# A change to a kernel

A Trainium2 kernel in raw Bass. Each change is traced through the code before it is run; then its result is given, and at the end why.

## The inputs

From the reference program:

~~~python
D_MODEL = 1024
BATCH = 1
SEQ = 256
DEPTH = 1
HEAD_DIM = 64
MOBA_HEADS = 8
MOBA_WIDTH = MOBA_HEADS * HEAD_DIM
MOBA_BLOCK = 256
MOBA_TOPK = 3
MOBA_Q_CHUNK = 16
DIFF_HEADS = 4
DIFF_QK_DIM = HEAD_DIM
DIFF_V_DIM = 2 * HEAD_DIM
DIFF_WIDTH = DIFF_HEADS * DIFF_V_DIM
MIX_WIDTH = MOBA_WIDTH + DIFF_WIDTH
IN_SPLITS = (MOBA_WIDTH, MOBA_WIDTH, MOBA_WIDTH,
             DIFF_HEADS * 2 * DIFF_QK_DIM, DIFF_HEADS * 2 * DIFF_QK_DIM, DIFF_WIDTH)
IN_COLS = sum(IN_SPLITS)
ATTN_Q_BLOCK = 128
ROPE_THETA = 10000.0
EPS = 1e-6
NEG_INF = -1e30
PEER_HEADS = 8
PEER_NKEYS = 128
PEER_EXPERTS = PEER_NKEYS * PEER_NKEYS
PEER_DK = 256
PEER_HALF = PEER_DK // 2
PEER_TOPK = 16
PEER_TOK_CHUNK = 128
MEM_LEN = 256
N_BRANCH = 3
MIX_W = D_MODEL // 2
CONV_K = 3
SB_HEADS = 8
SB_HEAD_DIM = MIX_W // SB_HEADS
SB_BLOCK = 128
RET_HEADS = 4
RET_HEAD_DIM = MIX_W // RET_HEADS
RET_CHUNK = 128
XA_HEADS = 4
XA_HEAD_DIM = D_MODEL // XA_HEADS
D_FF = 4 * D_MODEL
ROPE_BASE = 10000.0
def setup_inputs(seed=0):
    out = dict(first_inputs(seed))
    for name, value in second_inputs(seed + 1).items():
        if name != "x":
            out[name + "_2"] = value
    return out
def setup_inputs(seed=0):
    import zlib
    import numpy as np
    out = dict(_drawn_inputs(seed))
    spreads = {}
    factors = {'attn_norm': 3.49,
     'q_norm_moba': 6.968,
     'k_norm_moba': 8.0,
     'q_norm_diff': 8.0,
     'k_norm_diff': 8.0,
     'lambda_k1': 183.936,
     'lambda_q2': 7.039,
     'lambda_k2': 8.0,
     'moba_out_gain': 7.491,
     'diff_out_gain': 8.0,
     'ffn_norm': 8.0,
     'norm_mix_g_2': 3.257,
     'b_gate_2': 8.0,
     'conv_b_2': 7.764,
     'ret_norm_g_2': 8.0,
     'norm_xa_g_2': 8.0,
     'norm_mem_g_2': 8.0,
     'norm_mlp_g_2': 16.607,
     'final_g_2': 21.632,
     'lambda_q1': 64.0}
    for name, (base, spread) in spreads.items():
        noise = np.random.default_rng([zlib.crc32(name.encode()), seed]).standard_normal(out[name].shape)
        drawn = base * np.exp(spread * noise) if base else spread * noise
        out[name] = __import__('jax').numpy.asarray(drawn.astype(out[name].dtype))
    for name, factor in factors.items():
        out[name] = (out[name] * factor).astype(out[name].dtype)
    return out
~~~

## The kernel

This version passes the check below. Parts that the changes do not touch are left out, as marked.

~~~python
from contextlib import ExitStack
import numpy as np
import concourse.bass as bass
from concourse import mybir
F32 = mybir.dt.float32
F32R = mybir.dt.float32r
U32 = mybir.dt.uint32
ALU = mybir.AluOpType
ACT = mybir.ActivationFunctionType
AX = mybir.AxisListType.X
P = 128
D = 1024
KT = D // P
T = 256
TT = T // P
# ... lines 16 to 21 left out
SC = 384
# ... lines 23 to 29 left out
CHUNK_AT = [16 * (h - AHEAD_HEADS) + at for h in range(AHEAD_HEADS, PEER_H) for at in (3, 7)]
SUB_AT = {16 * (h - AHEAD_HEADS) + 11: h for h in range(AHEAD_HEADS, PEER_H)}
CHUNK_AT += [CHUNK_AT[-1] + 9 + 4 * i for i in range(12)]
HI_AT = {at - 10: i for i, at in enumerate(CHUNK_AT) if at >= 10}
LOW_AT = {max(at - 2, 8): i for i, at in enumerate(CHUNK_AT)}
# ... lines 35 to 37 left out
MIX_AT = [MIX_TURNED + 12 + 2 * i for i in range(4)]
DIAGS = 8
# ... lines 40 to 48 left out
STREAM = [("w_in", 24), ("xk", 4), ("w_out", 8), ("query", 16), ("xv0", 4), ("xv1", 4), ("xk_late", 4),
          ("in_nat", 20), ("in_sqk", 8), ("in_conv", 12), ("in_gate", 24), ("branch", 12), ("w_o", 8),
          ("xq", 8), ("xo", 8), ("mlp_up", 32), ("mlp_down", 32)]
FIRST = {}
N_CHUNKS = 0
for _name, _n in STREAM:
    FIRST[_name] = N_CHUNKS
# ... lines 56 to 77 left out
MOVED = ("w_in", "w_out", "xv0", "xv1", "in_nat", "w_o", "xo", "mlp_down")
BEFORE = {"ffn": "w_out", "mix": "xk_late", "xa": "w_o", "mlp": "xo", "final": "mlp_down"}
HALVES = {"mix": [(0, 0), (1, 0), (0, 1), (1, 1)]}
for _name in ("ffn", "xa", "mlp", "final"):
    HALVES[_name] = [(0, 0), (0, 1), (1, 0), (1, 1)]
NORMS = ["attn", "mem", "ffn", "mix", "xa", "mlp", "final"]
UNSCALED = ("attn", "ffn", "xa", "mlp")
# ... lines 85 to 87 left out
def keys_done(step):
    return sum(n for at, n in KEY_PIECES.items() if at < step)
def plan():
    order = []
    def add(key, chunk=None):
        order.append((key, chunk))
    def norm(name):
        for g in range(4):
            add((name, "hT", g))
# ... lines 97 to 101 left out
    def transposed(name, n, first):
        for c in range(n):
            add((name, c), first + 2 * c + 1)
    norm("attn")
# ... lines 106 to 108 left out
    for step in range(12 + 4):
# ... lines 110 to 112 left out
        if step in KEY_PIECES:
            add(None, FIRST["xk"] + keys_done(step + 1) // KT - 1)
# ... lines 115 to 120 left out
        if step == 1:
            norm("mem")
# ... lines 123 to 136 left out
    norm("ffn")
# ... lines 138 to 143 left out
        for key, chunk in values(n):
# ... lines 145 to 187 left out
    norm("xa")
    transposed("xq", 4, FIRST["xq"])
    for h in range(4):
        add(("xs", h))
    for h in range(5):
        if h < 4:
            add(("xpT", h))
        if h > 0:
# ... lines 196 to 202 stand in the diff
        if key is None:
            last = chunk
            continue
        last = chunk if chunk is not None else last
        results += chunk is None and key[0] != "y"
        if key[0] == "y":
            bank = 4 + 2 * key[1] + key[2]
        else:
            among = key[0] in ("query", "sub", "xv", "xk_late") or key in (("mixh", 0, 0), ("mixh", 0, 1), ("in_nat", 0, 0))
            first = key[0] == "w_in" or key[:2] == ("attn", "hT")
# ... lines 213 to 245 left out
def split_order():
    keys = []
    for name in ("attn", "mem", "mixT", "ffn", "mix", "reT", "sbT", "xa", "xo_h", "mlp"):
        if name == "mix":
            keys += [("mixh", t, q) for t in range(TT) for q in range(2)]
        elif name in NORMS:
            keys += [(name, "hT", g) for g in range(4)]
# ... lines 253 to 255 left out
def build(nc, x_in, mem_in, stream, sub_keys, experts, ffn_rows, c1_in, c2_in, c3_in, fg_in, out):
    at = plan()
    with ExitStack() as ctx:
        sems = {}
        def S(name):
            if name not in sems:
                sems[name] = ctx.enter_context(nc.semaphore(name))
            return sems[name]
        start = -(-nc.sbuf_base // 256) * 256
        place = [0]
        def tensor_at(name, shape, dtype, off):
            return nc.alloc_sbuf_tensor_at(name, [P] + shape, dtype, offset=start + 4 * off)
        def tensor(name, shape, dtype=F32):
            off = place[0]
            place[0] += -(-int(np.prod(shape)) // 8) * 8
            assert start + 4 * place[0] <= nc.sbuf_usable_end
            return tensor_at(name, shape, dtype, off)
        ring = tensor("ring", [RING, CHUNK])
# ... lines 274 to 281 stand in the diff
        diag_mem = tensor("diag", [DIAGS * P])
        stat = tensor("stat", [448])
        c1 = tensor("c1", [N_C1])
        late_rows = tensor_at("late_rows", [2 * KT * T], F32, hT_at)
        first_hT = tensor_at("first_hT", [2, KT, T], F32R, arena_at + 2048)
        conv_hl = tensor_at("conv_hl", [2, 4, T], F32R, arena_at + 23424)
        sb_hl = tensor_at("stick_hl", [2, 4, T], F32R, arena_at + 21376)
        re_hl = tensor_at("ret_hl", [2, 4, T], F32R, arena_at + 14848)
        hid_hl = tensor_at("hidden_hl", [2, 32, T], F32R, arena_at + 16384)
        banks = [ctx.enter_context(nc.psum_tensor(f"bank{b}", [P, 512], F32)) for b in range(8)]
        slot_loaded = [S(f"slot_loaded{s}") for s in range(RING)]
        bank_evacuated = [S(f"bank_evacuated{b}") for b in range(8)]
        chunk_done, result_done = S("chunk_done"), S("result_done")
        def A(off, n):
            return arena[:, off:off + n]
# ... lines 297 to 311 left out
        def w_part(mem, c, cols=slice(0, CHUNK)):
# ... lines 313 to 315 left out
        hT = [(hT_hi[:, k, :], hT_lo[:, k, :]) for k in range(KT)]
        hT_1 = [(first_hT[:, 0, k, :], first_hT[:, 1, k, :]) for k in range(KT)]
        hT_of = {m: hT_1 if m == "ffn" else hT for m in NORMS}
# ... lines 319 to 339 left out
        head_step = [banks[POWER_BANK][:, 16 * g:16 * g + 16] for g in range(4)]
# ... lines 341 to 373 left out
        gate = A(25472, 6144).rearrange("p (n k t) -> p n k t", n=3, k=KT)
        o_stick, o_ret, rsq = tiles(A(11776, 1024)), tiles(A(12800, 1024)), A(13824, 1024)
        brT = [conv_hl, sb_hl, re_hl]
        merge = A(0, 2048).rearrange("p (k t) -> p k t", k=KT)
        c3_parts = [(11264, 0, 512), (16896, 512, 1920), (31616, 2432, 256)]
        o_c3 = {k: A(a + o - first, n) for k, (o, n) in C3.items()
                for a, first, w in c3_parts if first <= o < first + w}
        r_mu, r_ss, r_rs = stats(8), stats(8), stats(8)
        xn2 = tiles(A(0, 2048))
        mkT = A(8192, 2048).rearrange("p (j t) -> p j t", j=8)
        mv = tiles(A(10240, 2048))
        xqT = A(12288, 2048).rearrange("p (j t) -> p j t", j=8)
        xp = A(14336, 2048).rearrange("p (h t n) -> p h t n", h=4, t=TT)
# ... lines 387 to 394 stand in the diff
            bank, uses = at[key][0]
            if uses:
                pe.wait_ge(bank_evacuated[bank], uses)
            return banks[bank]
        def take(eng, key):
            (bank, _), chunk, results, _ = at[key]
            if key[0] == "y":
                eng.wait_ge(S("y_done"), 2 * key[1] + key[2] + 1)
            elif chunk is None:
                eng.wait_ge(result_done, results)
            else:
                eng.wait_ge(chunk_done, chunk + 1)
            return banks[bank]
        def evac_sem(key):
            return bank_evacuated[at[key][0][0]]
        def wait_evacuated(eng, key):
            bank, uses = at[key][0]
            eng.wait_ge(bank_evacuated[bank], uses + 1)
# ... lines 413 to 427 left out
            def link(self, ins):
                self.mark(ins)
                self.sync()
        split_at = split_order()
        def nat_keys(name):
            if name == "y":
                return [(("y", t, half), t, slice(512 * half, 512 * half + 512))
                        for t in range(TT) for half in range(2)]
            return [((name, n, t), t, slice(512 * n, 512 * n + 512)) for n in range(2) for t in range(TT)]
        ADDED = {"ffn": "w_out", "mix": "y", "xa": "w_o", "mlp": "xo", "final": "mlp_down"}
# ... lines 438 to 458 left out
        def _(pe):
            def weight(c, cols):
                return w_part(w_hi_mem, c, cols), w_part(w_lo_mem, c, cols)
            def wait_weight(c):
                pe.wait_ge(S("lo_made"), c + 1)
# ... lines 464 to 467 left out
            def natural(name, kc, n, lhs, first, ready=None):
                out_t = [open_bank(pe, (name, n, t)) for t in range(TT)]
                def pair(i, t):
                    for kk in range(2):
                        k = 2 * i + kk
                        mm = product(out_t[t][:, :], [part[:, t * P:(t + 1) * P] for part in lhs(k)],
                                     weight(first + n * kc + i, slice(kk * 512, (kk + 1) * 512)),
                                     k == 0, k == 2 * kc - 1)
                    return mm
                tail = RING if at[(name, n, 0)][1] is None else 0
                for i in range(kc - tail):
# ... lines 479 to 481 left out
                    for t in range(TT):
                        mm = pair(i, t)
                    mm.then_inc(chunk_done, 1)
                if tail:
                    for i in range(kc - tail, kc):
                        wait_weight(first + n * kc + i)
                        mm = pair(i, 0)
                    mm.then_inc(result_done, 1)
                    for i in range(kc - tail, kc):
                        pair(i, 1).then_inc(chunk_done, 1)
            def transposed_into(out_, c, ready, rhs):
                for k in range(KT):
                    if ready and k % 2 == 0:
                        ready(k // 2)
                    mm = product(out_, weight(c, slice(k * P, (k + 1) * P)), rhs(k), k == 0, k == KT - 1)
                mm.then_inc(chunk_done, 1)
            def transposed(name, pair, ready=None, rhs=lambda k: hT[k]):
                bank = open_bank(pe, (name, pair))
                for j in range(2):
                    c = FIRST[name] + 2 * pair + j
                    wait_weight(c)
                    transposed_into(bank[:, j * T:(j + 1) * T], c, ready if j == 0 else None, rhs)
            def keep_busy(bank, n):
                for _ in range(n):
                    pe.matmul(bank[:, 0:T], ident, ident.unsqueeze(1).to_broadcast([P, 2, P]), start=True, stop=True)
            def turn(key, parts, busy=0, ready=None):
                bank = open_bank(pe, key)
# ... lines 509 to 511 left out
                for i, part in enumerate(parts):
                    mm = pe.transpose(bank[:, i * P:(i + 1) * P], part, ident)
                mm.then_inc(result_done, 1)
            def norm(name, src):
                four = [open_bank(pe, (name, "hT", g)) for g in range(4)]
                for t in range(TT):
                    if name == "attn":
                        pe.wait_ge(S(f"x_loaded{t}"), 16)
                    elif name in UNSCALED:
                        for key, tile, _ in nat_keys(ADDED[name]):
                            if tile == t:
                                wait_evacuated(pe, key)
                    else:
                        pe.wait_ge(S("xn_ready"), 2 * scaled_seq[name] + t + 1)
                    for g in range(4):
                        for i in range(2):
                            k = 2 * g + i
                            mm = pe.transpose(four[g][:, i * T + t * P:i * T + (t + 1) * P],
                                              src[:, t, k * P:(k + 1) * P], ident)
                        if t == TT - 1:
                            mm.then_inc(result_done, 1)
            def normed(name):
                return lambda g: wait_evacuated(pe, (name, "hT", g))
            def h_(k):
                return hT[k]
# ... lines 537 to 539 left out
            norm("attn", xs)
            for n in range(6):
                natural("w_in", 4, n, h_, FIRST["w_in"], normed("attn") if n == 0 else None)
# ... lines 543 to 548 left out
            def score(m, busy=0):
                q, k = (0, 1) if m < 8 else (2, 3)
                pair, r = m % 8 // 2, 64 * (m % 2)
                bank = open_bank(pe, ("score", m))
# ... lines 553 to 557 left out
                pe.matmul(bank[:, P:SC], qkT[q][r:r + 64, pair, P:T], qkT[k][r:r + 64, pair, 0:T],
# ... lines 559 to 563 left out
            def attend(key, probs, v, w):
                bank = open_bank(pe, key)
# ... lines 566 to 573 left out
            def memory(piece):
                i, k = piece // KT, piece % KT
                c = FIRST["xk"] + i
                if i % 2 == 0 and k == 0:
                    xk_banks[i // 2] = open_bank(pe, ("xk", i // 2))
                if k == 0:
                    wait_weight(c)
                mm = product(xk_banks[i // 2][:, i % 2 * T:(i % 2 + 1) * T], weight(c, slice(k * P, (k + 1) * P)),
                             hT[k], k == 0, k == KT - 1)
                if k == KT - 1:
                    mm.then_inc(chunk_done, 1)
            for step in range(16):
# ... lines 586 to 590 left out
                if step == 1:
                    norm("mem", memn)
                    turn_heads(TURN_ORDER[4:6])
                if step in KEY_PIECES:
                    if keys_done(step) == 0:
                        for g in range(4):
                            normed("mem")(g)
# ... lines 598 to 610 left out
            def out_pair(i, t):
                n, g = OUT_CHUNKS[i]
                for kk in range(2):
                    k = 2 * g + kk
                    mm = product(out_banks[n, t][:, :], [part[:, t * P:(t + 1) * P] for part in hT_1[k]],
                                 weight(FIRST["w_out"] + i, slice(kk * 512, (kk + 1) * 512)),
                                 k == 4, k == 3)
                return mm
            turn_mix(0)
            out_banks = {(n, t): open_bank(pe, ("w_out", n, t)) for n in range(2) for t in range(TT)}
            keep_busy(out_banks[0, 0], 4)
            for i in range(6):
# ... lines 623 to 627 left out
                for t in range(TT):
                    mm = out_pair(i, t)
                mm.then_inc(chunk_done, 1)
            for i in range(6, 8):
                wait_weight(FIRST["w_out"] + i)
                mm = out_pair(i, 0)
            mm.then_inc(result_done, 1)
            for i in range(6, 8):
                out_pair(i, 1).then_inc(chunk_done, 1)
            norm("ffn", xs)
            pe.wait_ge(S("subk_loaded"), 16)
            def sub_scores(h):
                wait_evacuated(pe, ("query", h))
                bank = open_bank(pe, ("sub", h))
                for t in range(TT):
                    for w in range(2):
                        i = 2 * t + w
                        mm = pe.matmul(bank[:, i * P:(i + 1) * P], queryT[:, h % 2, w, t * P:(t + 1) * P],
                                       subk[:, 2 * h + w, :], start=True, stop=True)
                mm.then_inc(result_done, 1)
            for kind, h in QUERY_ORDER:
                if kind == "query":
                    transposed("query", h, normed("ffn") if h == 0 else None, h_1)
                else:
                    sub_scores(h)
            def value_chunk(i, xv_banks):
                wait_weight(FIRST["xv0"] + i)
                for tile in range(TT):
                    for kk in range(2):
                        k = 2 * (i % 4) + kk
                        mm = product(xv_banks[tile][:, :], [part[:, tile * P:(tile + 1) * P] for part in hT[k]],
                                     weight(FIRST["xv0"] + i, slice(kk * 512, (kk + 1) * 512)), k == 0, k == KT - 1)
                mm.then_inc(chunk_done, 1)
# ... lines 661 to 664 left out
            def first_columns(i, t, out_):
                wait_weight(FIRST["in_nat"] + i)
                wait_evacuated(pe, ("mixh", t, i // 2))
                for kk in range(2):
                    k = 2 * i + kk
                    mm = product(out_[:, :], [part[:, t * P:(t + 1) * P] for part in hT[k]],
                                 weight(FIRST["in_nat"] + i, slice(kk * 512, (kk + 1) * 512)), k == 0, k == KT - 1)
                return mm
            for t in range(TT):
                y_banks = [open_bank(pe, ("y", t, half)) for half in range(2)]
# ... lines 675 to 677 left out
                for i in range(n_tile):
                    slot = t * n_tile + i
                    if slot in (CHUNK_AT[-12], CHUNK_AT[-8]):
                        xv_banks = [open_bank(pe, ("xv", int(slot == CHUNK_AT[-8]), tile)) for tile in range(TT)]
                    if slot in CHUNK_AT:
                        i_chunk = CHUNK_AT.index(slot)
                        h, j = AHEAD_HEADS + i_chunk // 2, i_chunk % 2
                        if h >= PEER_H + 4:
                            n = h - PEER_H - 4
                            if j == 0:
                                xk_bank = open_bank(pe, ("xk_late", n))
                            wait_weight(FIRST["xk_late"] + 2 * n + j)
                            transposed_into(xk_bank[:, j * T:(j + 1) * T], FIRST["xk_late"] + 2 * n + j, None, h_)
                        elif h >= PEER_H:
                            value_chunk(i_chunk - 2 * (PEER_H - AHEAD_HEADS), xv_banks)
                        else:
                            if j == 0:
                                q_bank = open_bank(pe, ("query", h))
                            wait_weight(FIRST["query"] + 2 * h + j)
                            transposed_into(q_bank[:, j * T:(j + 1) * T], FIRST["query"] + 2 * h + j, None,
# ... lines 698 to 702 left out
                    if slot in MIX_AT:
                        if slot == MIX_AT[0]:
                            first_bank = open_bank(pe, ("in_nat", 0, 0))
                        mm = first_columns(MIX_AT.index(slot), 0, first_bank)
                        if slot == MIX_AT[-1]:
                            mm.then_inc(result_done, 1)
                    pe.wait_ge(S("diag_made"), slot + 1)
                    for half in range(2):
                        mm = pe.matmul(y_banks[half][:, :], diag[:, slot % DIAGS, :],
                                       rows_buf[BUFFER[slot]][:, D + 512 * half:D + 512 * half + 512],
                                       start=(i == 0), stop=(i == n_tile - 1))
                        if i == n_tile - 1:
                            mm.then_inc(S("y_done"), 1)
                    if i < n_tile - 1:
                        mm.then_inc(S("slot_used"), 1)
            turn_rows(1)
            first_bank = open_bank(pe, ("in_nat", 0, 1))
            keep_busy(first_bank, 3)
            for i in range(4):
                first_columns(i, 1, first_bank).then_inc(chunk_done, 1)
# ... lines 723 to 734 left out
            def score_T(key, kT_, qT_):
                bank = open_bank(pe, key)
                pe.matmul(bank[:, 0:T], kT_[:, 0:P], qT_, start=True, stop=True)
                pe.matmul(bank[:, T:SC], kT_[:, P:T], qT_[:, P:T], start=True, stop=True)\
# ... lines 739 to 757 left out
            for h in range(8):
                pe.wait_ge(S("softplus_ready"), h // 4 + 1)
                bank = open_bank(pe, ("cum", h))
                tri, ones = o_c3["tri"], o_c3["ones"]
                pe.matmul(bank[:, 0:P], tri, ebuf[:, h, 0:P], start=True, stop=True)
                pe.matmul(bank[:, P:T], tri, ebuf[:, h, P:T], start=True, stop=False)
                pe.matmul(bank[:, P:T], ones, ebuf[:, h, T:SC], start=False, stop=True)
                pe.matmul(bank[:, T:SC], tri, ebuf[:, h, T:SC], start=True, stop=True).then_inc(result_done, 1)
            for c in range(6, 12):
                transposed("in_gate", c)
            for q in range(2):
                bank = open_bank(pe, ("so", q))
                for i in range(4):
# ... lines 771 to 775 left out
                    pe.matmul(o[:, 64:128], a[:, P:T], v[0], start=True, stop=False)
                    mm = pe.matmul(o[:, 64:128], a[:, T:SC], v[1], start=False, stop=True)
                mm.then_inc(result_done, 1)
# ... lines 779 to 786 left out
            for n in range(3):
# ... lines 788 to 790 left out
                for c in range(2):
                    for half in range(2):
                        ch = FIRST["branch"] + 4 * n + 2 * c + half
                        bank = open_bank(pe, ("branch", n, c, half))
                        wait_weight(ch)
                        for dd in range(2):
                            for k in range(4):
                                mm = product(bank[:, dd * T:(dd + 1) * T],
                                             weight(ch, slice(k * 256 + dd * P, k * 256 + (dd + 1) * P)),
                                             (brT[n][:, 0, k, :], brT[n][:, 1, k, :]), k == 0, k == 3)
                        mm.then_inc(chunk_done, 1)
            for n in range(2):
                natural("w_o", 4, n, h_, FIRST["w_o"], (lambda g: pe.wait_ge(S("merged"), g + 1)) if n == 0 else None)
            norm("xa", xs)
            for c in range(4):
                transposed("xq", c, normed("xa") if c == 0 else None)
# ... lines 807 to 809 left out
            for h in range(4):
                bank = open_bank(pe, ("xs", h))
                for t in range(TT):
                    for kk in range(2):
                        mm = pe.matmul(bank[:, t * T:(t + 1) * T], xqT[:, 2 * h + kk, t * P:(t + 1) * P],
                                       mkT[:, 2 * h + kk, :], start=(kk == 0), stop=(kk == 1))
                mm.then_inc(result_done, 1)
            for step in range(5):
# ... lines 818 to 822 left out
                h = step - 1
                wait_evacuated(pe, ("xpT", h))
                bank = open_bank(pe, ("xo_h", h))
                for dd in range(2):
                    for m in range(2):
                        mm = pe.matmul(bank[:, dd * T:(dd + 1) * T],
                                       mv[:, m, (2 * h + dd) * P:(2 * h + dd + 1) * P], xpT[:, h, m, :],
                                       start=(m == 0), stop=(m == 1))
                mm.then_inc(result_done, 1)
# ... lines 832 to 842 stand in the diff
            made = [0]
            def hi_parts(last):
                while made[0] <= min(last, N_CHUNKS - 1):
                    c = made[0]
                    act.wait_ge(slot_loaded[c % RING], 16 * (c // RING + 1))
                    if c >= RING:
                        act.wait_ge(chunk_done, c - RING + 1)
                    nc.scalar.activation(w_part(w_hi_mem, c), ring[:, c % RING, :], ACT.Copy)\
                      .then_inc(S("hi_made"), 1)
                    made[0] += 1
            def hi_before(key):
                last = at[key][3]
                ahead = last + RING - 1 if last >= 0 else 1
                hi_parts(min(ahead, FIRST["query"] + 2 * AHEAD_HEADS - 1) if key[0] in ("query", "sub") else ahead)
            def copy_out(key, dst, scale=1.0, n=512, last=True, src=None):
                hi_before(key)
                bank = take(act, key)
                ins = nc.scalar.activation(dst, bank[:, 0:n] if src is None else src(bank), ACT.Copy, scale=scale)
                if last:
                    ins.then_inc(evac_sem(key), 1)
            def split_hi(key, dsts, gains=None):
                hi_before(key)
                bank = take(act, key)
                for i, dst in enumerate(dsts):
                    ins = nc.scalar.activation(dst[0], bank[:, i * T:(i + 1) * T], ACT.Copy,
                                               scale=1.0 if gains is None else gains[i])
                ins.then_inc(S("split_hi"), 1)
            def sumsq(name, src, junk, of=range(TT)):
                if name not in HALVES:
                    for t in range(TT):
                        if name == "attn":
                            act.wait_ge(S(f"x_loaded{t}"), 16)
                        nc.scalar.activation(junk[:, t, :], src[:, t, :], ACT.Square,
# ... lines 876 to 879 left out
                for i, (n, t) in enumerate(SUMS[name]):
# ... lines 881 to 886 left out
                    cols = slice(512 * n, 512 * n + 512)
                    nc.scalar.activation(junk[:, t, cols], src[:, t, cols], ACT.Square,
                                         accum_out=ss[name][:, n, t:t + 1]).then_inc(S("sumsq"), 1)
            def sub_out(h):
                hi_before(("sub", h))
                act.wait_ge(S("rstd"), 2 * seq["ffn"] + TT)
                bank = take(act, ("sub", h))
# ... lines 894 to 896 left out
                ins.then_inc(evac_sem(("sub", h)), 1)
            def norm_out(name, gcol):
                for g in range(4):
                    ks = (2 * g, 2 * g + 1)
                    split_hi((name, "hT", g), [hT_of[name][k] for k in ks], [gcol[:, k:k + 1] for k in ks])
# ... lines 902 to 905 left out
            for n in range(6):
                for t in range(TT):
                    hi_before(("w_in", n, t))
                    bank = take(act, ("w_in", n, t))
                    if n < 4:
                        nc.scalar.activation(sq1[n][:, t * 512:(t + 1) * 512], bank[:, :], ACT.Square)\
# ... lines 912 to 946 left out
            def att_square(units, cols):
                for u in units:
                    wait_evacuated(act, ("pv", u))
                nc.scalar.activation(xn[:, :, cols], att[:, :, cols], ACT.Square).then_inc(S("att_squares"), 1)
# ... lines 951 to 953 left out
            for step in range(13):
# ... lines 955 to 964 left out
                if step == 9:
                    att_square(range(8, 12), slice(512, 1024))
# ... lines 967 to 973 left out
            att_square(range(8), slice(0, 512))
# ... lines 975 to 1017 left out
            def mix_half_hi(t):
                for q in range(2):
                    hi_before(("mixh", t, q))
                    bank = take(act, ("mixh", t, q))
                    for i in range(4):
                        k = 4 * q + i
                        ins = nc.scalar.activation(hT_hi[:, k, t * P:(t + 1) * P], bank[:, i * P:(i + 1) * P], ACT.Copy,
# ... lines 1025 to 1074 left out
            def sigmoid_gate(c):
                hi_before(("in_gate", c))
                bank = take(act, ("in_gate", c))
                for i in range(2):
                    j = 2 * c + i
                    ins = nc.scalar.activation(gate[:, j // KT, j % KT, :], bank[:, i * T:(i + 1) * T], ACT.Sigmoid,
                                               bias=con("b_gate")[:, j:j + 1])
                ins.then_inc(evac_sem(("in_gate", c)), 1)
# ... lines 1083 to 1105 left out
            sumsq("xa", xs, xn2, (0,))
            norm_out("xa", con("g_xa"))
            sumsq("xa", xs, xn2, (1,))
            for c in range(4):
                copy_out(("xq", c), xqT[:, 2 * c:2 * c + 2, :])
            for h in range(4):
                hi_before(("xs", h))
                act.wait_ge(S("xmaxes"), h + 1)
                bank = take(act, ("xs", h))
                for t in range(TT):
                    i = 2 * h + t
                    ins = nc.scalar.activation(xp[:, h, t, :], bank[:, t * T:(t + 1) * T], ACT.Exp,
                                               bias=xmax[:, i:i + 1], scale=score_scale[:, t:t + 1], accum_out=xsum[:, i:i + 1])
                ins.then_inc(evac_sem(("xs", h)), 1)
            for h in range(5):
                if h < 4:
                    copy_out(("xpT", h), xpT[:, h, :, :])
                if h > 0:
                    split_hi(("xo_h", h - 1), [hT[2 * h - 2], hT[2 * h - 1]])
            act.dma_start(fgain, fg_in).then_inc(S("fg_loaded"), 16)
# ... lines 1126 to 1140 stand in the diff
            own = Own(pool, "pool_own")
            def rsqrt(dst, src, inv_n, done):
                own.link(nc.gpsimd.tensor_scalar(dst, src, inv_n, EPS, ALU.mult, ALU.add))
                w = dst.shape[1]
                nc.gpsimd.tensor_tensor(dst, dst, minus_half[:, 0:w], ALU.pow).then_inc(done, 1)
            def norm_tile(name, t):
                pool.wait_ge(S("sumsq"), sums_before(name, t))
                dst, first = rstd[name][:, t:t + 1], ss[name][:, 0, t:t + 1]
                if name in HALVES:
                    own.link(nc.gpsimd.tensor_scalar(first, first, 1.0 / D, EPS, ALU.mult, ALU.add))
                    own.link(nc.gpsimd.tensor_scalar(dst, ss[name][:, 1, t:t + 1], 1.0 / D, first, ALU.mult, ALU.add))
                else:
                    own.link(nc.gpsimd.tensor_scalar(dst, first, 1.0 / D, EPS, ALU.mult, ALU.add))
                nc.gpsimd.tensor_tensor(dst, dst, minus_half[:, 0:1], ALU.pow).then_inc(S("rstd"), 1)
            def norm(name):
                if name in BEFORE:
                    lo_parts(LAST[BEFORE[name]] + (RING if name in UNSCALED else 0))
                norm_tile(name, 0)
                if name in BEFORE:
                    lo_parts(LAST[BEFORE[name]] + RING - 2)
                norm_tile(name, 1)
            made = [0]
            def lo_part(c):
                pool.wait_ge(S("hi_made"), c + 1)
                nc.gpsimd.tensor_tensor(w_part(w_lo_mem, c), ring[:, c % RING, :], w_part(w_hi_mem, c).bitcast(F32),
                                        ALU.subtract).then_inc(S("lo_made"), 1)
            def lo_parts(last):
                while made[0] <= min(last, N_CHUNKS - 1):
                    c = made[0]
                    if c in DVE_CHUNKS:
                        i = DVE_CHUNKS.index(c)
                        pool.wait_ge(S("lo_by_dve"), i + 1)
                        nc.gpsimd.memset(lo_mark[:, i:i + 1], 0.0).then_inc(S("lo_made"), 1)
                    else:
                        lo_part(c)
                    made[0] += 1
            own.link(nc.gpsimd.memset(minus_half, -0.5))
            norm("attn")
            lo_parts(FIRST["w_in"] + 15)
            norm("mem")
            lo_parts(FIRST["w_out"] + 2)
            pool.wait_ge(S("att_sums"), 1)
            rsqrt(o_rs[:, 16:24], o_ss[:, 16:24], 1.0 / 128, S("att_rstd"))
            lo_parts(FIRST["w_out"] + 3)
            pool.wait_ge(S("att_sums"), 2)
            rsqrt(o_rs[:, 0:16], o_ss[:, 0:16], 1.0 / 64, S("att_rstd"))
            lo_parts(LAST["w_out"] + 1)
            norm_tile("ffn", 0)
            lo_parts(LAST["w_out"] + 3)
            norm_tile("ffn", 1)
            lo_parts(FIRST["query"] + FIRST_LO - 1)
            def gather(slot):
# ... lines 1193 to 1199 left out
                elif b >= 11:
                    pool.wait_ge(chunk_done, LAST["xk_late"] + 1)
# ... lines 1202 to 1207 left out
            for slot in range(SLOTS):
                if slot in LOW_AT:
                    lo_parts(FIRST["query"] + 2 * AHEAD_HEADS + LOW_AT[slot])
                if slot == CHUNK_AT[-1] + 2 * PEER_K:
                    lo_parts(LAST["xk_late"] + RING)
                if slot == (PEER_H + 2) * PEER_K:
                    norm_tile("mix", 0)
                gather(slot)
            norm_tile("mix", 1)
# ... lines 1217 to 1224 stand in the diff
            v = nc.vector
            def split_lo(key, dsts, gains=None):
                bank = take(dve, key)
                dve.wait_ge(S("split_hi"), split_at[key])
                for i, dst in enumerate(dsts):
                    b = bank[:, i * T:(i + 1) * T]
                    if gains is None:
                        ins = v.tensor_tensor(dst[1], b, dst[0].bitcast(F32), ALU.subtract)
                    else:
                        ins = v.scalar_tensor_tensor(dst[1], b, gains[i], dst[0].bitcast(F32), ALU.mult, ALU.subtract)
                ins.then_inc(evac_sem(key), 1)
# ... lines 1236 to 1239 left out
            def norm_low(name, gcol):
                for g in range(4):
                    ks = (2 * g, 2 * g + 1)
                    split_lo((name, "hT", g), [hT_of[name][k] for k in ks], [gcol[:, k:k + 1] for k in ks])
            def add(key, t, cols):
                bank = take(dve, key)
                if key[0] == "mlp_down":
                    v.scalar_tensor_tensor(xs[:, t, cols], bank[:, :], hidden_scale[:, t:t + 1], xs[:, t, cols],
                                           ALU.mult, ALU.add).then_inc(evac_sem(key), 1)
                    return
                v.tensor_tensor(xs[:, t, cols], xs[:, t, cols], bank[:, :], ALU.add).then_inc(evac_sem(key), 1)
# ... lines 1251 to 1262 left out
            def low_part(c):
                dve.wait_ge(S("hi_made"), c + 1)
                v.tensor_tensor(w_part(w_lo_mem, c), ring[:, c % RING, :], w_part(w_hi_mem, c).bitcast(F32),
                                ALU.subtract).then_inc(S("lo_by_dve"), 1)
# ... lines 1267 to 1292 left out
            for g in range(4):
# ... lines 1294 to 1302 left out
                for t in range(TT):
                    bank = take(dve, ("w_in", g, t))
                    qt = bank[:, :].rearrange("p (h m n) -> p h m n", m=w, n=64)
                    o1 = banks[ROPE_BANK + t][:, :].rearrange("p (h m n) -> p h m n", m=w, n=64)
# ... lines 1307 to 1312 left out
                    v.tensor_tensor(o2[:, :, :, 32:64], qt[:, :, :, 0:32],
                                    sg[:, :, 32:64].unsqueeze(1).to_broadcast([P, nh, w, 32]), ALU.mult)\
                     .then_inc(evac_sem(("w_in", g, t)), 1)
# ... lines 1316 to 1319 left out
                for t in range(TT):
                    turned = banks[ROPE_BANK + t][:, :]
# ... lines 1322 to 1327 left out
                for t in range(TT):
                    ins = v.tensor_tensor(proj1[g][:, t, :].rearrange("p (h n) -> p h n", n=64),
                                          banks[ROPE_BANK + t][:, :].rearrange("p (h n) -> p h n", n=64),
# ... lines 1331 to 1336 left out
            own.link(v.tensor_tensor(lam[:, 4:5], lam[:, 3:4], lam[:, 2:3], ALU.subtract))
# ... lines 1338 to 1346 left out
            for step in range(12 + 3):
                if step < 12:
                    for m in maps_of(HEAD_ORDER[step]):
                        bank = take(dve, ("score", m))
                        for t, cols in ((0, slice(0, P)), (1, slice(P, SC))):
# ... lines 1352 to 1354 left out
                        ins.then_inc(evac_sem(("score", m)), 1)
                if 1 <= step < 13:
# ... lines 1357 to 1361 left out
                    if u >= 8:
                        own.link(v.scalar_tensor_tensor(prec[:, 2 * a + 2:2 * a + 4], prec[:, 2 * a + 2:2 * a + 4],
                                                        lam[:, 5:6], psums[:, 2 * a:2 * a + 2], ALU.mult, ALU.mult))
                        for t, cols in ((0, slice(0, P)), (1, slice(P, SC))):
# ... lines 1366 to 1371 left out
                if 2 <= step < 14 and HEAD_ORDER[step - 2] in TURNED_BY_DVE:
                    u = HEAD_ORDER[step - 2]
                    bank = take(dve, ("pT", u))
                    v.tensor_copy(pT[:, u, :], bank[:, 0:SC]).then_inc(evac_sem(("pT", u)), 1)
# ... lines 1376 to 1384 left out
                if step >= 3:
                    u = HEAD_ORDER[step - 3]
                    bank = take(dve, ("pv", u))
                    a, w = maps_of(u)[0], 64 if u < 8 else P
                    o = u * 64 if u < 8 else 512 + (u - 8) * P
                    v.tensor_tensor(att[:, :, o:o + w], tiles(bank[:, 0:2 * w]),
                                    prec[:, 2 * a:2 * a + 2].unsqueeze(2).to_broadcast([P, 2, w]), ALU.mult)\
                     .then_inc(evac_sem(("pv", u)), 1)
# ... lines 1393 to 1417 left out
            def experts_of(u, first, n, done):
                ks = slice(first, first + n)
# ... lines 1420 to 1496 left out
            def mix_half_lo(t):
                for q in range(2):
                    key = ("mixh", t, q)
                    bank = take(dve, key)
                    dve.wait_ge(S("split_hi"), split_at[key])
                    for i in range(4):
                        k = 4 * q + i
                        ins = v.scalar_tensor_tensor(hT_lo[:, k, t * P:(t + 1) * P], bank[:, i * P:(i + 1) * P],
                                                     con("g_mix")[:, k:k + 1],
                                                     hT_hi[:, k, t * P:(t + 1) * P].bitcast(F32), ALU.mult, ALU.subtract)
                    ins.then_inc(evac_sem(key), 1)
# ... lines 1508 to 1544 left out
            for h in range(8):
                bank = take(dve, ("z", h))
                v.scalar_tensor_tensor(z2[:, h, :], bank[:, 0:SC], 0.125, o_c3["mask"], ALU.mult, ALU.add)\
                 .then_inc(evac_sem(("z", h)), 1)
# ... lines 1549 to 1559 left out
            for h in range(4):
                bank = take(dve, ("rs", h))
                v.tensor_tensor(sT[:, h, :], bank[:, 0:SC], o_c3["decay"][:, h * SC:(h + 1) * SC], ALU.mult)\
                 .then_inc(evac_sem(("rs", h)), 1)
# ... lines 1564 to 1572 left out
            for j in range(4):
                own.mark(v.scalar_tensor_tensor(cv[:, 2, j, 1:T], u[:, j, 0:T - 1], cw[:, 4 + j:5 + j],
                                                cv[:, 2, j, 1:T], ALU.mult, ALU.add))
            own.sync()
            for j in range(4):
                own.mark(v.scalar_tensor_tensor(cv[:, 2, j, 2:T], u[:, j, 0:T - 2], cw[:, j:j + 1],
                                                cv[:, 2, j, 2:T], ALU.mult, ALU.add))
# ... lines 1580 to 1582 left out
            v.tensor_tensor(conv_hl[:, 1], cv[:, 0], conv_hl[:, 0].bitcast(F32), ALU.subtract)\
# ... lines 1584 to 1588 left out
            for h in range(8):
                bank = take(dve, ("cum", h))
                v.tensor_tensor(z2[:, h, :], z2[:, h, :], bank[:, 0:SC], ALU.subtract).then_inc(evac_sem(("cum", h)), 1)
# ... lines 1592 to 1596 left out
            own.link(v.tensor_tensor(oh, oh, r_mu.unsqueeze(2).to_broadcast([P, 8, 128]), ALU.subtract))
# ... lines 1598 to 1612 left out
            for n in range(3):
                for c in range(2):
                    for half in range(2):
# ... lines 1616 to 1619 left out
                        bank = take(dve, key)
                        if n == 0:
                            wait_evacuated(dve, ("in_gate", (n * KT + k) // 2))
                            v.tensor_tensor(merge[:, k:k + 2, :], bank[:, :].rearrange("p (k t) -> p k t", k=2), g2,
                                            ALU.mult).then_inc(evac_sem(key), 1)
                        else:
                            wait_evacuated(dve, ("in_gate", (n * KT + k) // 2))
                            wait_evacuated(dve, ("branch", n - 1, c, half))
                            v.tensor_tensor(g2, bank[:, :].rearrange("p (k t) -> p k t", k=2), g2,
                                            ALU.mult).then_inc(evac_sem(key), 1)
                            wait_evacuated(dve, key)
                            own.mark(v.tensor_tensor(merge[:, k:k + 2, :], merge[:, k:k + 2, :], g2, ALU.add))
                        if n == 2:
                            own.sync()
                            own.link(v.tensor_copy(hT_hi[:, k:k + 2, :], merge[:, k:k + 2, :]))
                            v.tensor_tensor(hT_lo[:, k:k + 2, :], merge[:, k:k + 2, :],
                                            hT_hi[:, k:k + 2, :].bitcast(F32), ALU.subtract).then_inc(S("merged"), 1)
            add_and_scale("xa", None)
            norm_low("xa", con("g_xa"))
            dve.wait_ge(S("rstd"), 2 * seq["xa"] + TT)
            own.link(v.tensor_scalar(score_scale, rstd["xa"], 1.0 / 16, None, ALU.mult))
            for h in range(4):
                bank = take(dve, ("xs", h))
                own.link(v.tensor_reduce(xmax[:, 2 * h:2 * h + 2], tiles(bank[:, :]), AX, ALU.max, negate=True))
                v.tensor_tensor(xmax[:, 2 * h:2 * h + 2], xmax[:, 2 * h:2 * h + 2], score_scale, ALU.mult)\
                 .then_inc(S("xmaxes"), 1)
            for h in range(4):
                wait_evacuated(dve, ("xs", h))
                own.link(v.reciprocal(xrec[:, 2 * h:2 * h + 2], xsum[:, 2 * h:2 * h + 2]))
                own.mark(v.tensor_scalar(xp[:, h, 0, :], xp[:, h, 0, :], xrec[:, 2 * h:2 * h + 1], None, ALU.mult))
                v.tensor_scalar(xp[:, h, 1, :], xp[:, h, 1, :], xrec[:, 2 * h + 1:2 * h + 2], None, ALU.mult)\
                 .then_inc(S("xprobs"), 1)
            for h in range(4):
# ... lines 1653 to 1664 stand in the diff
                dve.wait_ge(S("rstd"), 2 * seq["final"] + t + 1)
                dve.wait_ge(S("fg_loaded"), 16)
                v.scalar_tensor_tensor(y_out[:, t, :], xs[:, t, :], rstd["final"][:, t:t + 1], fgain,
                                       ALU.mult, ALU.mult).then_inc(S("y_ready"), 1)
            add_and_scale("final", to_output)
def natural_chunks(w):
    k, n = w.shape
    w = w.reshape(k // 256, 2, P, n // 512, 512)
# ... lines 1673 to 1680 left out
def columns(vec):
    return np.asarray(vec).reshape(-1, P).T
def tokens(a):
    return a.reshape(TT, P, -1).transpose(1, 0, 2).reshape(P, -1)
def rotary_tables(dim):
    inv = (1.0 / (np.float32(10000.0) ** (np.arange(0, dim, 2, dtype=np.float32) / np.float32(dim)))).astype(np.float32)
    ang = (np.arange(T, dtype=np.float32)[:, None] * inv[None, :]).astype(np.float32)
# ... lines 1688 to 1705 left out
def kernel(**inputs):
# ... lines 1707 to 1714 left out
    cb, cc, ch, sq, sk, sv, rq, rk, rv, rg = seg
    parts = {
# ... lines 1717 to 1720 left out
        "in_sqk": transposed_chunks(np.concatenate([sq, sk], 1)),
# ... lines 1722 to 1731 left out
        "mlp_up": transposed_chunks(a["w_up_2"][0]),
        "mlp_down": natural_chunks(a["w_down_2"][0]),
# ... lines 1734 to 1738 left out
        np.eye(P, dtype=f), rows(np.arange(16, dtype=f)), columns(a["attn_norm"]), columns(a["ffn_norm"]),
# ... lines 1740 to 1762 left out
    return r.results[0]["out"].reshape(1, T, D)
~~~

## The check

Each version is built for the chip and then run in the instruction-level simulator with its race detector on. The run must end, and the outputs must be finite and agree with the reference within bounds. A version can fail by a data race, a semaphore race, a deadlock, NaN or inf, wrong values, a read of memory that it has not written, or a refusal by the build. The simulator fills memory that was never written with NaN and refuses most reads of bytes that still belong to an earlier tile.

## Change 1, to the kernel above

~~~diff
--- before.py
+++ after.py
@@ -196,7 +196,8 @@
             add(("xo_h", h - 1))
     natural("xo", 2, 4, FIRST["xo"])
     norm("mlp")
-    transposed("mlp_up", 16, FIRST["mlp_up"])
+    for c in range(32):
+        add(("mlp_up", c), FIRST["mlp_up"] + c)
     natural("mlp_down", 2, 16, FIRST["mlp_down"])
     table, results, last, turn, uses = {}, 0, -1, 0, [0] * 8
     for key, chunk in order:
@@ -274,8 +275,8 @@
         w_hi_mem = tensor("w_hi", [HOMES[-1]], F32R)
         w_lo_mem = tensor("w_lo", [HOMES[-1]], F32R)
         hT_at = place[0]
-        hT_hi = tensor("hT_hi", [KT, T], F32R)
-        hT_lo = tensor("hT_lo", [KT, T], F32R)
+        hT_both = tensor("hT", [2, KT, T], F32R)
+        hT_hi, hT_lo = hT_both[:, 0, :, :], hT_both[:, 1, :, :]
         arena_at = place[0]
         arena = tensor("arena", [32768])
         xs = tensor("x_res", [TT, D])
@@ -387,8 +388,8 @@
         xpT = A(16384, 2048).rearrange("p (h m t) -> p h m t", h=4, m=2)
         xmax, xsum, xrec = stats(8), stats(8), stats(8)
         score_scale, hidden_scale = stats(TT), stats(TT)
-        relu = [A(2048 + 512 * i, 512) for i in range(4)]
-        square = [A(4096 + 512 * i, 512) for i in range(4)]
+        relu = [A(2048 + 256 * i, 256) for i in range(8)]
+        low_sum = [A(4096 + 256 * i, 256) for i in range(2)]
         y_out = tiles(A(6144, 2048))
         fgain = A(10240, 1024)
         def open_bank(pe, key):
@@ -832,11 +833,22 @@
             for n in range(2):
                 natural("xo", 4, n, h_, FIRST["xo"], (lambda g: wait_evacuated(pe, ("xo_h", g))) if n == 0 else None)
             norm("mlp", xs)
-            for c in range(16):
-                transposed("mlp_up", c, normed("mlp") if c == 0 else None)
+            for c in range(32):
+                bank = open_bank(pe, ("mlp_up", c))
+                wait_weight(FIRST["mlp_up"] + c)
+                for k in range(KT):
+                    if c == 0 and k % 2 == 0:
+                        normed("mlp")(k // 2)
+                    hi, lo = weight(FIRST["mlp_up"] + c, slice(k * P, (k + 1) * P))
+                    if k:
+                        pe.matmul(bank[:, 0:T], lo, hT_hi[:, k, :], start=False, stop=False)
+                    mm = pe.matmul(bank[:, :], hi, hT_both[:, :, k, :], start=(k == 0), stop=(k == KT - 1))
+                    if k == 0:
+                        pe.matmul(bank[:, 0:T], lo, hT_hi[:, k, :], start=False, stop=False)
+                mm.then_inc(chunk_done, 1)
             for n in range(2):
                 natural("mlp_down", 16, n, lambda k: (hid_hl[:, 0, k, :], hid_hl[:, 1, k, :]), FIRST["mlp_down"],
-                        (lambda i: pe.wait_ge(S("hidden"), i + 1)) if n == 0 else None)
+                        (lambda i: wait_evacuated(pe, ("mlp_up", 2 * i + 1))) if n == 0 else None)
         @block.scalar
         def _(act):
             own = Own(act, "act_own")
@@ -1126,15 +1138,15 @@
             sumsq("mlp", xs, xn2, (0,))
             norm_out("mlp", con("g_mlp"))
             sumsq("mlp", xs, xn2, (1,))
-            for c in range(16):
-                if c >= 4:
-                    act.wait_ge(S("hidden"), c - 3)
+            for c in range(32):
+                if c >= 8:
+                    wait_evacuated(act, ("mlp_up", c - 8))
                 hi_before(("mlp_up", c))
-                bank = take(act, ("mlp_up", c))
-                own.link(nc.scalar.activation(relu[c % 4], bank[:, :], ACT.Relu))
-                nc.scalar.activation(hid_hl[:, 0, 2 * c:2 * c + 2, :],
-                                     relu[c % 4].rearrange("p (j t) -> p j t", j=2), ACT.Square)\
-                  .then_inc(evac_sem(("mlp_up", c)), 1)
+                act.wait_ge(S("up_sums"), c + 1)
+                bank = banks[at["mlp_up", c][0][0]]
+                nc.scalar.activation(relu[c % 8], bank[:, 0:T], ACT.Relu).then_inc(S("relu"), 1)
+                act.wait_ge(S("relu"), c + 1)
+                nc.scalar.activation(hid_hl[:, 0, c, :], relu[c % 8], ACT.Square).then_inc(S("hidden_hi"), 1)
             sumsq("final", xs, xn2)
         @block.gpsimd
         def _(pool):
@@ -1217,8 +1229,11 @@
             lo_parts(FIRST["in_gate"] + 11 + RING + 4)
             pool.wait_ge(S("ret_sums"), 1)
             rsqrt(r_rs, r_ss, 1.0 / 128, S("ret_rstd"))
-            for name in ("xa", "mlp", "final"):
-                norm(name)
+            norm("xa")
+            lo_parts(FIRST["mlp_down"] + 7)
+            for t in range(TT):
+                norm_tile("mlp", t)
+            norm("final")
         @block.vector
         def _(dve):
             own = Own(dve, "dve_own")
@@ -1653,12 +1668,20 @@
                 split_lo(("xo_h", h), [hT[2 * h], hT[2 * h + 1]])
             add_and_scale("mlp", None)
             norm_low("mlp", con("g_mlp"))
-            for c in range(16):
-                wait_evacuated(dve, ("mlp_up", c))
-                r, sq = relu[c % 4], square[c % 4]
-                own.link(v.tensor_tensor(sq, r, r, ALU.mult))
-                v.tensor_tensor(hid_hl[:, 1, 2 * c:2 * c + 2, :], sq.rearrange("p (j t) -> p j t", j=2),
-                                hid_hl[:, 0, 2 * c:2 * c + 2, :].bitcast(F32), ALU.subtract).then_inc(S("hidden"), 1)
+            for c in range(32 + 1):
+                if c < 32:
+                    bank = take(dve, ("mlp_up", c))
+                    own.link(v.tensor_copy(low_sum[c % 2], bank[:, T:2 * T]))
+                    v.tensor_tensor(bank[:, 0:T], bank[:, 0:T], low_sum[c % 2], ALU.add).then_inc(S("up_sums"), 1)
+                if c > 0:
+                    key = ("mlp_up", c - 1)
+                    bank = banks[at[key][0][0]]
+                    dve.wait_ge(S("relu"), c)
+                    own.link(v.scalar_tensor_tensor(bank[:, 0:T], bank[:, 0:T], 0.0, relu[(c - 1) % 8],
+                                                    ALU.max, ALU.mult))
+                    dve.wait_ge(S("hidden_hi"), c)
+                    v.tensor_tensor(hid_hl[:, 1, c - 1, :], bank[:, 0:T], hid_hl[:, 0, c - 1, :].bitcast(F32),
+                                    ALU.subtract).then_inc(evac_sem(key), 1)
             dve.wait_ge(S("rstd"), 2 * seq["mlp"] + TT)
             own.link(v.tensor_tensor(hidden_scale, rstd["mlp"], rstd["mlp"], ALU.mult))
             def to_output(t):
~~~

### Trace

1. The hunks in order.
- plan: `mlp_up` goes from 16 bank uses to 32, key c tied to chunk `FIRST["mlp_up"] + c`.
- `hT_hi`, `hT_lo` become views of one tensor `hT_both` [2, KT, T], same 4096 words at `hT_at`.
- `relu` becomes 8 buffers of 256 words at arena 2048..4095; `square` goes; `low_sum` is 2 buffers at 4096..4607.
- PE: per chunk, a 512-wide matmul on `hT_both[:, :, k, :]` and a 256-wide one on `hT_hi`; `mlp_down` waits on `bank_evacuated`.
- ACT: Relu from `bank[:, 0:T]`, Square into `hid_hl[:, 0, c, :]`; semaphores `up_sums`, `relu`, `hidden_hi`.
- Pool: `lo_parts(FIRST["mlp_down"] + 7)` before `norm_tile("mlp", t)`.
- DVE: 33 trips, add in PSUM, max-multiply in PSUM, subtract, evacuate.

2. Accumulation flags. At k = 0 the `hi` matmul has `start=True` and writes all 512 columns, one bank. The `lo` matmul follows with `start=False` and adds into 0:256. For k = 1..7 `lo` comes first, then `hi`; `mm.then_inc(chunk_done, 1)` sits on the k = 7 `hi` matmul, the last issued. The Trainium skill, "PSUM — Partial Sum Buffer", states that matmuls complete in program order and that a matmul without `first_mm` adds where the bit is set. Columns 0:256 hold hi·hi + lo·hi, columns 256:512 hold hi·lo. One open group per bank, 32 increments as before.

3. Operands. The moving operand is [128, 2, 256] float32r with step 2048 elements, 512 in all. The DVE add reads one PSUM tensor and `low_sum` from SBUF; the max-multiply reads one PSUM tensor and `relu`. All PSUM writes are fp32. Legal. max(x, 0)·relu(x) is relu², the value `square` held before.

4. PSUM order on one bank, c = 0, 5, 31. DVE `take` waits `chunk_done`, copies, links, adds, raises `up_sums` to c + 1. ACT waits for c + 1, reads, raises `relu` to c + 1. DVE at trip c + 1 waits `relu >= c + 1` before writing that bank again. Its subtract waits `hidden_hi >= c + 1` and increments the evacuation, which `open_bank` awaits. The max-multiply reads what the add wrote; `relu` follows `up_sums`, which fires on the add's completion. Trip 32 handles key 31 with `relu >= 32`, `hidden_hi >= 32`, both reached. No two engines meet on a bank.

5. SBUF reuse. `relu[c % 8]` is rewritten at c = 8 after `wait_evacuated(act, ("mlp_up", 0))`, which follows DVE's read and `hidden_hi`. `low_sum[0]` is written at trip 0, read by add 0, rewritten at trip 2. In trip 1, `dve.wait_ge(S("relu"), 1)` implies add 0 finished. Closed. `low_sum[1]` at trip 3 has `relu >= 2` from trip 2. `mlp_down` pair i reads k = 2i, 2i + 1 and waits for key 2i + 1 only. Key 2i's subtract is an earlier DVE instruction, and `own.link` in the next trip syncs on a later DVE instruction; the lines of `Own` are left out. DVE's queue is strict FIFO, so this is a remote risk.

6. The Pool reorder. Before, `norm("mlp")` made low parts to `LAST["xo"] + RING`, about mlp_up chunk RING − 1, then ran `norm_tile`. Now Pool first runs `lo_parts(FIRST["mlp_down"] + 7)`. Each `lo_part(c)` waits `hi_made >= c + 1`. Question: does ACT make the high part of mlp_down chunk 7 without anything Pool does later?

7. In its `mlp_up` loop ACT makes high parts only through `hi_before(key)`, with `ahead = last + RING - 1`. In plan `last = chunk if chunk is not None else last`, so `at[key][3]` for ("mlp_up", c) is taken as `FIRST["mlp_up"] + c`; the line that stores it is left out. `FIRST["mlp_down"]` is `FIRST["mlp_up"] + 32`. The last call in the loop, c = 31, reaches `FIRST["mlp_up"] + 30 + RING`, that is `FIRST["mlp_down"] + RING - 2`. Pool needs `FIRST["mlp_down"] + 7`, so RING ≥ 9 would cover it there. RING is left out. Lines printed bound it: `tail = RING` and `range(kc - tail)` with kc = 4, and the explicit two-chunk tail `range(6, 8)`, point to RING at most 4. The loop therefore ends at or below mlp_down chunk 2.

8. The remaining high parts come inside `sumsq("final", xs, xn2)`, whose waiting lines are left out, or nowhere else printed on ACT. In the passing code all 32 mlp_down high parts must be made there, since Pool's `norm("final")` needs `LAST["mlp_down"]`. So ACT enters `sumsq("final")` and makes chunks onward, each under `act.wait_ge(chunk_done, c - RING + 1)`. For mlp_down chunk 7 with RING = 4 that needs PE to finish mlp_down chunk 3, with RING = 2 chunk 5.

9. Does PE reach those chunks? It needs `lo_made` up to that chunk, which Pool supplies in order inside the same `lo_parts`, and `wait_evacuated(pe, ("mlp_up", 2 * i + 1))`. Evacuations come from DVE's loop, which waits for other engines on `chunk_done`, `relu` and `hidden_hi` only. `dve.wait_ge(S("rstd"), 2 * seq["mlp"] + TT)` stands after the loop. "mlp" is in `UNSCALED`, so PE's `norm("mlp", xs)` waits on the `xo` evacuations, not on `rstd`. `add_and_scale("mlp", None)` has its body left out; the separate `rstd` wait after it indicates none inside. ACT's loop has no `rstd` wait. Chain: hi 7, PE chunk 7 − RING, evacuations, none needing `rstd["mlp"]`. Pool then runs `norm_tile("mlp", t)`, whose `sumsq` counts ACT raised before its loop. No cycle through Pool.

10. Banks for `mlp_down`. `natural` opens two banks for n = 0 after 32 `mlp_up` uses; each `open_bank` waits for an `mlp_up` evacuation that DVE reaches without PE. For n = 1 the banks were also last used by `mlp_up` or by n = 0, as plan rotates; the rotation is left out. `hidden_scale` is ready by mlp_down chunk 7, before the first add at chunk 15.

11. Cycle inside the loop. ACT at c runs `hi_before` up to chunk c + RING − 1, needing `chunk_done` for chunk c − 1, already done. PE chunk c needs hi c, made at ACT trip c − RING + 1, after Relu c − RING. PE's bank wait needs the evacuation of an earlier key c − B, which DVE gives at trip c − B + 1 after `take` of chunk c − B + 1. With B ≥ 2 rotating banks that chunk precedes c. At c = 31, `hi_before` needs chunk 30 only. Open.

12. `rstd` increments stay in order xa, mlp, final. `late_rows` still overlays `hT_at` with 4096 words. `relu` and `low_sum` lie within the old 2048..6143 range and are written before each read.

13. No fault follows from the printed lines. The riskiest new access is DVE's rewrite of `bank[:, 0:T]` after ACT's read, closed by `dve.wait_ge(S("relu"), c)`. Residual risks are the single evacuation wait of step 5 and Pool's long run in steps 7 to 9. The forecast is a pass.

Verdict before the run: it passes the check (chance of passing: 72 in 100).

### Result

The version passed the check. It also gave the right result on a Trainium2 chip.

## Why change 1 passed

A near version read memory that it had not written, or went out of bounds:

~~~text
RuntimeError: Attempt to read data for sbuf tensor hT_both_59 (id: 16) accessed memory that's potentially conflicting with
  - hT_hi_52 (line 268, 
~~~

From that version to this one:

~~~diff
--- before.py
+++ after.py
@@ -276,6 +276,6 @@
         w_lo_mem = tensor("w_lo", [HOMES[-1]], F32R)
         hT_at = place[0]
-        hT_hi = tensor("hT_hi", [KT, T], F32R)
-        hT_lo = tensor("hT_lo", [KT, T], F32R)
+        hT_both = tensor("hT", [2, KT, T], F32R)
+        hT_hi, hT_lo = hT_both[:, 0, :, :], hT_both[:, 1, :, :]
         arena_at = place[0]
         arena = tensor("arena", [32768])
@@ -284,5 +284,4 @@
         stat = tensor("stat", [448])
         c1 = tensor("c1", [N_C1])
-        hT_both = tensor_at("hT_both", [2, KT, T], F32R, hT_at)
         late_rows = tensor_at("late_rows", [2 * KT * T], F32, hT_at)
         first_hT = tensor_at("first_hT", [2, KT, T], F32R, arena_at + 2048)
~~~

The new 512-wide matmul reads `hT_both[:, :, k, :]`, high and low parts in one operand. It holds because of `hT_hi, hT_lo = hT_both[:, 0, :, :], hT_both[:, 1, :, :]`. Both names are views of the single tensor `tensor("hT", [2, KT, T], F32R)`. So `split_hi` and `split_lo`, reached through `norm_out("mlp", ...)` and `norm_low("mlp", ...)`, write the tensor that PE reads. `normed("mlp")(k // 2)` at c = 0 orders those writes before the read.

The near version kept `hT_hi` and `hT_lo` as separate tensors and laid `tensor_at("hT_both", [2, KT, T], F32R, hT_at)` over the same 4096 words. No printed instruction wrote under that name. The message names the read tensor `hT_both_59` and the conflicting `hT_hi_52`; in the diff that introduces the name, that matmul is the only instruction with `hT_both` as an operand.

The rule comes from the message and the stated check: most reads are refused when the bytes belong to another tensor. The near version's addresses and waits are the same, so the fault is likely the checker's alone; no chip run of the near version is shown. `late_rows` overlays `hT_at` in both versions, but its lines are left out, so its order against the reads of `hT` cannot be read from the printed code; this version passed with that overlay in place.

The trace in hindsight. The forecast was right. Steps 4, 9 and 11 decided it: bank order and no cycle through Pool. Step 1 noted the views, but no step asked who writes `hT_both` under that name, the risk the near version shows. Step 8 is false in one count: by step 7's own reckoning the `mlp_up` loop already makes the `mlp_down` high parts up to chunk RING − 2, so not all 32 are made in `sumsq("final", xs, xn2)`. Step 5 rested on the left-out `Own`; steps 7 to 9 on a guessed RING, `at[key][3]`, `sumsq` and `add_and_scale`; steps 10 and 11 on the bank rotation. The pass settles the single wait on key 2i + 1 and Pool's run to `FIRST["mlp_down"] + 7` for the simulated run, and the chip run gave the right result.

To carry over. When a change reads two adjacent SBUF tensors as one operand, check that writers and reader use one tensor: views of a single allocation passed here, while a second `tensor_at` name over the same bytes had its read refused.
